# A change to a kernel

A Trainium2 kernel in Tile for eight cores. Each change is traced through the code before it is run; then its result is given, and at the end why.

## The inputs

From the reference program:

~~~python
D_MODEL = 2048
BATCH = 1
SEQ = 512
DEPTH = 1
EPS = 1e-6
GM_HEADS = 8
GM_HEAD_DIM = 128
GM_W = GM_HEADS * GM_HEAD_DIM
GM_CHUNK = 128
ML_HEADS = 4
ML_QK_DIM = 128
ML_V_DIM = 256
ML_QK_W = ML_HEADS * ML_QK_DIM
ML_W = ML_HEADS * ML_V_DIM
ML_CHUNK = 128
ML_CONV = 4
MIX_W = GM_W + ML_W
SPLITS = [GM_W, GM_W, ML_QK_W, ML_QK_W, ML_W, ML_W, ML_HEADS, ML_HEADS]
PROJ_W = sum(SPLITS)
PEER_HEADS = 8
PEER_QDIM = 128
PEER_HALF = PEER_QDIM // 2
N_KEYS = 128
N_EXPERTS = N_KEYS * N_KEYS
PEER_TOPK = 16
PEER_TOKENS = 128
kernel_name = "hymba_gmlp_mlstm_peer_layer"
_drawn_inputs = setup_float32
def setup_float32(seed: int = 0) -> dict:
    key = jax.random.key(0)
    ks = jax.random.split(key, 24)
    f32 = jnp.float32
    nrm = lambda k, shp, s: jax.random.normal(k, shp, f32) * s
    gain = lambda k, n: 1.0 + 0.02 * jax.random.normal(k, (n,), f32)
    tri = jnp.tril(jnp.ones((GM_CHUNK, GM_CHUNK), f32))
    return {
        "x": jax.random.normal(ks[0], (BATCH, SEQ, D_MODEL), f32),
        "norm1_g": gain(ks[1], D_MODEL),
        "w_in": nrm(ks[2], (D_MODEL, PROJ_W), D_MODEL ** -0.5),
        "gm_vnorm_g": gain(ks[3], GM_W),
        "w_spatial": nrm(ks[4], (GM_HEADS, GM_CHUNK, GM_CHUNK), 0.5 * GM_CHUNK ** -0.5) * tri,
        "b_spatial": 1.0 + 0.01 * jax.random.normal(ks[5], (GM_HEADS, GM_CHUNK), f32),
        "ml_conv_w": nrm(ks[6], (ML_CONV, 2 * ML_QK_W), ML_CONV ** -0.5),
        "ml_conv_b": nrm(ks[7], (2 * ML_QK_W,), 0.01),
        "ml_b_i": nrm(ks[8], (ML_HEADS,), 0.1),
        "ml_b_f": jnp.linspace(3.0, 6.0, ML_HEADS, dtype=f32) + nrm(ks[9], (ML_HEADS,), 0.1),
        "gm_out_g": gain(ks[10], GM_W),
        "ml_out_g": gain(ks[11], ML_W),
        "w_out": nrm(ks[12], (MIX_W, D_MODEL), MIX_W ** -0.5),
        "norm2_g": gain(ks[13], D_MODEL),
        "peer_wq": nrm(ks[14], (D_MODEL, PEER_HEADS * PEER_QDIM), D_MODEL ** -0.5),
        "peer_k1": nrm(ks[15], (PEER_HEADS, N_KEYS, PEER_HALF), PEER_HALF ** -0.5),
        "peer_k2": nrm(ks[16], (PEER_HEADS, N_KEYS, PEER_HALF), PEER_HALF ** -0.5),
        "peer_u": nrm(ks[17], (N_EXPERTS, D_MODEL), D_MODEL ** -0.5),
        "peer_v": nrm(ks[18], (N_EXPERTS, D_MODEL), (PEER_HEADS * PEER_TOPK) ** -0.5),
        "final_g": gain(ks[19], D_MODEL),
    }
def setup_float32(seed=0):
    import zlib
    import numpy as np
    out = dict(_drawn_inputs(seed))
    spreads = {}
    factors = {'gm_vnorm_g': 64.0,
     'b_spatial': 64.0,
     'ml_conv_b': 8.0,
     'ml_b_i': 64.0,
     'gm_out_g': 19.48,
     'ml_out_g': 18.525,
     'norm2_g': 32.398,
     'final_g': 8.401}
    for name, (base, spread) in spreads.items():
        noise = np.random.default_rng([zlib.crc32(name.encode()), seed]).standard_normal(out[name].shape)
        drawn = base * np.exp(spread * noise) if base else spread * noise
        out[name] = __import__('jax').numpy.asarray(drawn.astype(out[name].dtype))
    for name, factor in factors.items():
        out[name] = (out[name] * factor).astype(out[name].dtype)
    return out
def setup_inputs():
    return {k: jnp.asarray(v).astype(jnp.bfloat16) for k, v in setup_float32(0).items()}
~~~

## The kernel

This version passes the check below.

~~~python
import numpy as np
import concourse.bass as bass
from concourse import mybir
from concourse.kernels.custom_comms.mesh import tile_mesh_allgather_device, tile_mesh_alltoall_device, tile_mesh_einops_device
BF = mybir.dt.bfloat16
F32 = mybir.dt.float32
U16 = mybir.dt.uint16
AF = mybir.ActivationFunctionType
AL = mybir.AluOpType
AX = mybir.AxisListType
GROUPS = [list(range(8))]
ALL = ("core_a", "core_b", "hbm")
EPS = 1e-6
def input_shard_spec():
    return {
        "peer_u": (ALL, None),
        "peer_v": (ALL, None),
        "peer_wq": (None, ALL),
        "peer_k1": (ALL, None, None),
        "peer_k2": (ALL, None, None),
        "w_out": (None, ALL),
        "norm2_g": (ALL,),
        "w_spatial": (ALL, None, None),
        "b_spatial": (ALL, None),
        "gm_vnorm_g": (ALL,),
        "gm_out_g": (ALL,),
        "ml_out_g": (ALL,),
    }
def kernel(tc, ins, outs):
    nc = tc.nc
    pid = nc.partition_id()
    hid = pid // 2
    qcol = (pid % 2) * 512 + hid * 128
    x = ins["x"][0]
    out = outs[0][0]
    w_in = ins["w_in"]
    selh_np = np.zeros((8, 4, 128), np.float32)
    for c in range(8):
        selh_np[c, c // 2, :] = 1.0
    selh_d = nc.inline_tensor(selh_np, name="selh_tab")
    sel_np = np.zeros((128, 2, 32), np.float32)
    for p in range(128):
        sel_np[p, 0, p % 16] = 1.0
        sel_np[p, 1, 16 + p % 16] = 1.0
    sel_d = nc.inline_tensor(sel_np.reshape(128, 64), name="sel_tab")
    s2_np = np.zeros((128, 128), np.float32)
    for p in range(128):
        for m in range(128):
            s2_np[p, m] = 1.0 if p % 16 == m % 16 else 0.0
    s2_d = nc.inline_tensor(s2_np, name="s2_tab")
    def ag(dst, src):
        tile_mesh_allgather_device(tc, dst, src, "R p f -> S p R f", replica_groups=GROUPS)
    def bc(cc, n, dst, src, pat="R p f -> S p R f", sizes=None):
        inc = cc.remote_dma_broadcast_einops(dst, src, remote_sem=cc.sems[n], repeat=pat, sizes=sizes)
        return lambda: cc.wait_inc(cc.sems[n], inc, acquire=[dst])
    import contextlib
    with contextlib.ExitStack() as es:
        cst = es.enter_context(tc.sbuf_pool(name="cst", bufs=1))
        ps = es.enter_context(tc.psum_pool(name="ps", bufs=8))
        wkr = es.enter_context(tc.sbuf_pool(name="wkr", bufs=4))
        ring = es.enter_context(tc.sbuf_pool(name="ring", bufs=25))
        bigp = es.enter_context(tc.sbuf_pool(name="bigp", bufs=2))
        es.enter_context(tc.manual_schedule())
        def rt(shape, dt, name):
            return ring.tile(shape, dt, name=name, tag="ring")
        def ut(name):
            return rt([128, 2048], BF, name)
        def pt(shape, dt, name):
            return ps.tile(shape, dt, name=name, tag="ps")
        pha = contextlib.ExitStack()
        pa = pha.enter_context(tc.sbuf_pool(name="pa", bufs=1))
        wk = pha.enter_context(tc.sbuf_pool(name="wka", bufs=1))
        ident = cst.tile([128, 128], BF, name="ident")
        identf = cst.tile([128, 128], F32, name="identf")
        onesf = cst.tile([128, 128], F32, name="onesf")
        nc.vector.memset(onesf[:], 1.0)
        nc.gpsimd.affine_select(identf[:], onesf[:], [[-1, 128]], compare_op=AL.is_equal, fill=0.0, base=0, channel_multiplier=1)
        nc.vector.tensor_copy(ident[:], identf[:])
        onesb = pa.tile([128, 128], BF, name="onesb")
        nc.vector.memset(onesb[:], 1.0)
        warm = pa.tile([128, 512], BF, name="warm")
        nc.vector.memset(warm[:], 0.0)
        epsa = cst.tile([128, 1], F32, name="epsa")
        nc.vector.memset(epsa[:], EPS)
        mhalf = cst.tile([128, 4], F32, name="mhalf")
        nc.vector.memset(mhalf[:], -0.5)
        ecst = cst.tile([128, 16], F32, name="ecst")
        nc.vector.memset(ecst[:], float(np.e))
        small = pa.tile([32, 128], BF, name="small")
        nc.vector.memset(small[:], 0.0)
        g1r = pa.tile([16, 128], BF, name="g1r")
        nc.scalar.dma_start(g1r[:], ins["norm1_g"][:].rearrange("(k p) -> k p", p=128))
        bif = pa.tile([4, 2], BF, name="bif")
        nc.scalar.dma_start(bif[:, 0:1], ins["ml_b_i"][:].unsqueeze(1))
        nc.scalar.dma_start(bif[:, 1:2], ins["ml_b_f"][:].unsqueeze(1))
        nc.scalar.dma_start(small[0:1, :], ins["gm_out_g"][:].unsqueeze(0))
        nc.scalar.dma_start(small[1:2, :], ins["ml_out_g"][:].unsqueeze(0))
        nc.scalar.dma_start(small[4:5, :], ins["b_spatial"][:, :])
        xs = [ut(f"xs{i}") for i in range(4)]
        wmv = pa.tile([128, 16, 136], BF, name="wmv")
        wgv = rt([128, 16, 128], BF, "wgv")
        wqk = rt([128, 16, 128], BF, "wqk")
        wu = rt([128, 16, 128], BF, "wu")
        wo = rt([128, 16, 128], BF, "wo")
        wout = pa.tile([128, 16, 256], BF, name="wout")
        xres = pa.tile([128, 4, 256], BF, name="xres")
        def wload(dst, col):
            nc.sync.dma_start(dst, w_in[:, bass.ds(col, 128)].rearrange("(k p) c -> p k c", p=128))
        for i in range(4):
            nc.sync.dma_start(xs[i][:], x[i * 128:(i + 1) * 128, :])
            if i == 1:
                wload(wmv[:, :, 0:128], pid * 128 + 3072)
                nc.sync.dma_start(wmv[:, :, 128:136], w_in[:, 5120:5128].rearrange("(k p) c -> p k c", p=128))
        wload(wqk[:], qcol + 2048)
        wload(wo[:], pid * 128 + 4096)
        wload(wgv[:], pid * 128 + 1024)
        wload(wu[:], pid * 128)
        cw = ins["ml_conv_w"]
        nc.gpsimd.dma_start(small[8:12, :], cw[:, bass.ds(qcol, 128)])
        cb = ins["ml_conv_b"][:].unsqueeze(0)
        nc.gpsimd.dma_start(small[12:13, :], cb[:, bass.ds(qcol, 128)])
        nc.gpsimd.dma_start(small[2:4, :], ins["norm2_g"][:].rearrange("(p a) -> a p", a=2))
        selh = pa.tile([4, 128], F32, name="selh")
        nc.gpsimd.dma_start(selh[:], selh_d[bass.ds(pid, 1)].rearrange("a b c -> (a b) c"))
        wsp = pa.tile([128, 128], BF, name="wsp")
        nc.gpsimd.dma_start(wsp[:], ins["w_spatial"][0])
        gvbc = pa.tile([128, 128], BF, name="gvbc")
        nc.gpsimd.dma_start(gvbc[:], ins["gm_vnorm_g"][:].unsqueeze(0).to_broadcast([128, 128]))
        kk12 = pa.tile([128, 128], BF, name="kk12")
        nc.gpsimd.dma_start(kk12[:, 0:64], ins["peer_k1"][0])
        nc.gpsimd.dma_start(kk12[:, 64:128], ins["peer_k2"][0])
        iota128 = cst.tile([128, 128], BF, name="iota128")
        nc.gpsimd.iota(iota128[:], [[1, 128]], base=0, channel_multiplier=0, allow_small_or_imprecise_dtypes=True)
        def rsq(dst, src, scale, eps, n=4):
            t = wkr.tile([128, n], F32, name="rsq_t")
            nc.vector.tensor_scalar(t[:], src, scale, eps, op0=AL.mult, op1=AL.add)
            nc.gpsimd.tensor_tensor(dst, t[:], mhalf[:, 0:n], op=AL.pow)
        def rsq_act(dst, src, scale, bias):
            t = wkr.tile([128, 4], F32, name="rsqa_t")
            nc.scalar.activation(t[:], src, AF.Ln, scale=scale, bias=bias)
            nc.scalar.activation(dst, t[:], AF.Exp, scale=-0.5)
        uT = []
        un = {}
        def after(d, ins):
            tc.add_manual_dep(d.ins, ins.ins.name, mybir.DependencyInfo(mybir.DependencyClass.Sync, mybir.DependencyReason.DATA), reason="bulk load behind an exchange")
        def load_un(e, gate=None):
            un[e] = ut("un")
            d = nc.sync.dma_start(un[e][:], ins["peer_u"][e * 128:(e + 1) * 128, :])
            if gate is not None:
                after(d, gate)
        pend = []
        fst = [0]
        def fpe(n):
            for _ in range(n):
                e, hh = fst[0] // 2, fst[0] % 2
                if e > 15:
                    return
                fst[0] += 1
                if hh == 0:
                    uT.append(rt([128, 16, 128], BF, "uTe"))
                p = pt([128, 8, 128], BF, "ptu")
                for k in range(8):
                    nc.tensor.transpose(p[:, k, :], un[e][:].rearrange("p (r c a) -> p r a c", r=8, a=2)[:, (hh * 8 + k) // 2, k % 2], ident[:])
                pend.append((uT[e], hh, p))
        def fev(engs):
            for c in engs:
                if pend:
                    t, hh, p = pend.pop(0)
                    (nc.vector.tensor_copy if c == "v" else nc.scalar.copy)(t[:, hh * 8:hh * 8 + 8, :], p[:])
        def fill(engs):
            for c in engs:
                fpe(1)
                fev(c)
        nc.scalar.preload_act_table_set("natural_log_exp_and_others")
        p = pt([128, 512], F32, "pwarm")
        for _ in range(10):
            nc.tensor.matmul(p[:], warm[:, 0:128], warm[:], start=True, stop=True)
        g1T = pa.tile([128, 16], F32, name="g1T")
        p = pt([128, 16], BF, "pg1")
        nc.tensor.transpose(p[:], g1r[:], ident[0:16, 0:16])
        nc.vector.tensor_copy(g1T[:], p[:])
        xT = [rt([128, 4, 512], BF, f"xT{i}") for i in range(4)]
        ss1 = pa.tile([128, 4], F32, name="ss1")
        r1 = pa.tile([128, 4], F32, name="r1")
        junk = rt([128, 2048], BF, "junk")
        sst = pa.tile([128, 8], F32, name="sst")
        def proj(i, w, n, name, extra=()):
            p = pt([128, n], F32, name)
            for k in range(16):
                nc.tensor.matmul(p[:], xT[k // 4][:, k % 4, i * 128:(i + 1) * 128], w[:, k, :], start=(k == 0), stop=(k == 15))
                if k % 4 == 2 and k // 4 < len(extra):
                    extra[k // 4]()
            return p
        def sqs(i):
            nc.scalar.activation(junk[:], xs[i][:], AF.Square, accum_out=ss1[:, i:i + 1])
        def xtr(P):
            for m in range(4):
                p = pt([128, 4, 256], BF, "ptx")
                for ii in range(2):
                    for k in range(4):
                        nc.tensor.transpose(p[:, k, ii * 128:(ii + 1) * 128], xs[2 * P + ii][:, (4 * m + k) * 128:(4 * m + k + 1) * 128], ident[:])
                for k in range(4):
                    dst = xT[m][:, k, P * 256:(P + 1) * 256]
                    sc1 = g1T[:, 4 * m + k:4 * m + k + 1]
                    if m < 3 or P == 0:
                        nc.vector.tensor_scalar(dst, p[:, k, :], sc1, None, op0=AL.mult)
                    else:
                        nc.scalar.activation(dst, p[:, k, :], AF.Copy, scale=sc1)
        sqs(0)
        sqs(1)
        xtr(0)
        pmvs = [proj(i, wmv, 136, "pmv") for i in range(2)]
        sqs(2)
        sqs(3)
        xtr(1)
        rsq(r1[:], ss1[:], 1.0 / 2048, EPS)
        r1h = pa.tile([128, 4], F32, name="r1h")
        nc.vector.tensor_scalar(r1h[:], r1[:], 0.5, None, op0=AL.mult)
        nc.sync.dma_start(wout[:], ins["w_out"][:, :].rearrange("(k p) c -> p k c", p=128))
        nc.sync.dma_start(xres[:], x[:, bass.ds(pid * 256, 256)].rearrange("(i p) c -> p i c", p=128))
        for e in range(2):
            load_un(e)
        rhl = pa.tile([128, 2, 4], BF, name="rhl")
        nc.gpsimd.tensor_copy(rhl[:, 0], r1[:])
        nc.gpsimd.tensor_tensor(rhl[:, 1], r1[:], rhl[:, 0], op=AL.subtract)
        dg = wk.tile([128, 2, 4, 128], BF, name="dg")
        for z in range(2):
            nc.gpsimd.tensor_tensor(dg[:, z], ident[:].unsqueeze(1).to_broadcast([128, 4, 128]), rhl[:, z].unsqueeze(2).to_broadcast([128, 4, 128]), op=AL.mult)
        vml = pa.tile([128, 4, 129], BF, name="vml")
        nc.vector.memset(vml[:, :, 128:129], 1.0)
        gts = pa.tile([128, 4, 8], F32, name="gts")
        for i in range(4):
            p = pmvs[i] if i < 2 else proj(i, wmv, 136, "pmv")
            nc.vector.tensor_scalar(gts[:, i, :], p[:, 128:136], r1[:, i:i + 1], None, op0=AL.mult)
            nc.vector.tensor_scalar(vml[:, i, 0:128], p[:, 0:128], r1[:, i:i + 1], None, op0=AL.mult)
        biff = pa.tile([4, 2], F32, name="biff")
        nc.vector.tensor_copy(biff[:], bif[:])
        gth = pa.tile([128, 2, 4, 8], BF, name="gth")
        nc.vector.tensor_copy(gth[:, 0], gts[:])
        nc.vector.tensor_tensor(gth[:, 1], gts[:], gth[:, 0], op=AL.subtract)
        pq = pt([128, 512], F32, "pqk")
        def qk_mm(k0, k1):
            for k in range(k0, k1):
                nc.tensor.matmul(pq[:], wqk[:, k, :], xT[k // 4][:, k % 4, :], start=(k == 0), stop=(k == 15))
        qk_mm(0, 4)
        pgi = pt([4, 512], F32, "pgi")
        pgf = pt([4, 512], F32, "pgf")
        for dst, c in ((pgf, 4), (pgi, 0)):
            for i in range(4):
                for z in range(2):
                    nc.tensor.matmul(dst[:, i * 128:(i + 1) * 128], gth[:, z, i, c:c + 4], ident[:], start=(z == 0), stop=(z == 1))
        gr1 = rt([4, 2, 512], F32, "gr1")
        gr2 = rt([4, 2, 512], F32, "gr2")
        gr3 = rt([4, 2, 512], F32, "gr3")
        g_ab, g_mf, gF, gB, gA, gM = [g[:, z] for g in (gr1, gr2, gr3) for z in range(2)]
        nc.scalar.activation(g_ab, pgf[:], AF.Abs, bias=biff[:, 1:2])
        nc.scalar.activation(g_ab, g_ab, AF.Exp, scale=-1.0)
        nc.scalar.activation(g_ab, g_ab, AF.Ln, bias=1.0)
        nc.scalar.preload_act_table_set("exp_and_others")
        nc.vector.tensor_scalar(g_mf, pgf[:], biff[:, 1:2], 0.0, op0=AL.add, op1=AL.min)
        smT = pa.tile([128, 32], F32, name="smT")
        psm = pt([128, 32], BF, "psm")
        nc.tensor.transpose(psm[:, 0:13], small[0:13, :], ident[0:13, 0:13])
        nc.vector.tensor_copy(smT[:, 0:13], psm[:, 0:13])
        pR = pt([128, 512], F32, "pR")
        for z in range(2):
            nc.tensor.matmul(pR[:], onesb[:], dg[:, z].rearrange("p a b -> p (a b)"), start=(z == 0), stop=(z == 1))
        Rbc = pa.tile([128, 512], F32, name="Rbc")
        nc.scalar.copy(Rbc[:], pR[:])
        qk_mm(4, 16)
        nc.vector.tensor_tensor_scan(gB, g_mf, g_ab, 0.0, op0=AL.add, op1=AL.subtract)
        nc.vector.scalar_tensor_tensor(gA, pgi[:], biff[:, 0:1], gB, op0=AL.add, op1=AL.subtract)
        nc.vector.tensor_tensor_scan(gM, gA, gA, 0.0, op0=AL.max, op1=AL.max)
        nc.gpsimd.tensor_tensor(gF, gB, gM, op=AL.add)
        nc.gpsimd.tensor_scalar(gF, gF, -1.0, 26.0, op0=AL.mult, op1=AL.min)
        wsm = pa.tile([128, 128], BF, name="wsm")
        nc.gpsimd.affine_select(wsm[:], wsp[:], [[-1, 128]], compare_op=AL.is_ge, fill=0.0, base=0, channel_multiplier=1)
        gMs = rt([4, 2, 512], BF, "gMs")
        nc.scalar.copy(gMs[:, 0], gM)
        selhb = pa.tile([4, 128], BF, name="selhb")
        nc.vector.tensor_copy(selhb[:], selh[:])
        raw = wk.tile([128, 515], F32, name="raw")
        nc.vector.memset(raw[:, 0:3], 0.0)
        nc.vector.tensor_tensor(raw[:, 3:515], pq[:], Rbc[:], op=AL.mult)
        cvth = rt([128, 2, 512], F32, "cvth")
        nc.scalar.activation(cvth[:, 0], raw[:, 0:512], AF.Identity, scale=smT[:, 8:9], bias=smT[:, 12:13])
        nc.vector.tensor_tensor(gMs[:, 1], gM, gMs[:, 0], op=AL.subtract)
        for t in range(1, 4):
            nc.vector.scalar_tensor_tensor(cvth[:, 0], raw[:, t:t + 512], smT[:, 8 + t:9 + t], cvth[:, 0], op0=AL.mult, op1=AL.add)
        qkl = pa.tile([128, 512], BF, name="qkl")
        qkT = pa.tile([128, 2, 512], BF, name="qkT")
        sst_all = pa.tile([128, 8, 8], F32, name="sst_all")
        qk_all = bigp.tile([128, 8, 512], BF, name="qk_all", tag="big")
        ybig = bigp.tile([128, 2, 8, 512], BF, name="ybig", tag="big")
        cc1 = contextlib.ExitStack()
        cc = cc1.enter_context(tc.collective(replica_groups=GROUPS, shared_outs=[qk_all[:], sst_all[:], ybig[:]], sems=4))
        og = pa.tile([128, 4, 128], F32, name="og")
        def o_mm(i, extra=()):
            p = proj(i, wo, 128, "ppo", extra)
            nc.scalar.activation(og[:, i, :], p[:], AF.Tanh, scale=r1h[:, i:i + 1])
        o_mm(0)
        o_mm(1)
        nc.scalar.activation(gF, gF, AF.Exp)
        nc.scalar.activation(cvth[:, 1], cvth[:, 0], AF.Tanh, scale=0.5)
        pM = pt([128, 512], F32, "pM")
        for z in range(2):
            nc.tensor.matmul(pM[:], selhb[:], gMs[:, z], start=(z == 0), stop=(z == 1))
        pc = pt([128, 8], F32, "pc")
        def pcol(n, g, i):
            return lambda: nc.tensor.matmul(pc[:, n:n + 1], g[:, i * 128:(i + 1) * 128], selh[:, 0:1], start=True, stop=True)
        o_mm(2, [pcol(i, gA, i) for i in range(4)])
        o_mm(3)
        acol = pa.tile([128, 8], F32, name="acol")
        Wt = []
        def decay_w(j):
            n = 512 - 128 * j
            w_j = pa.tile([128, n], F32, name=f"W{j}")
            nc.vector.tensor_scalar(w_j[:], pM[:, 128 * j:512], acol[:, j:j + 1], 0.0, op0=AL.subtract, op1=AL.max)
            Wt.append(w_j)
        nc.vector.scalar_tensor_tensor(qkl[:], cvth[:, 1], 1.0, cvth[:, 0], op0=AL.add, op1=AL.mult)
        wait_qk = bc(cc, 3, qk_all[:], qkl[:])
        nc.vector.tensor_copy(acol[:, 0:4], pc[:, 0:4])
        for j in range(4):
            decay_w(j)
        for j in range(4):
            nc.scalar.activation(Wt[j][:], Wt[j][:], AF.Exp, scale=-1.0)
            nc.gpsimd.affine_select(Wt[j][:, 0:128], Wt[j][:, 0:128], [[1, 128]], compare_op=AL.is_ge, fill=0.0, base=0, channel_multiplier=-1)
        nc.scalar.preload_act_table_set("gelu_apprx_tanh_and_others")
        pws = pt([128, 2, 128], BF, "pws")
        nc.tensor.transpose(pws[:, 0], wsm[:], ident[:])
        nc.tensor.transpose(pws[:, 1], kk12[:], ident[:])
        wsT = pa.tile([128, 128], BF, name="wsT")
        kT12 = cst.tile([128, 128], BF, name="kT12")
        gv = pa.tile([128, 4, 128], F32, name="gv")
        gvg = pa.tile([128, 4, 128], F32, name="gvg")
        nml = pa.tile([128, 4, 128], F32, name="nml")
        Dc = pa.tile([128, 4], F32, name="Dc")
        Sb = []
        def sqa(y, i, dst):
            sq = wk.tile([128, 128], F32, name="sq", bufs=2)
            nc.scalar.activation(sq[:], y[:, i, :], AF.Square, accum_out=dst)
        def gv_mm(i):
            p = proj(i, wgv, 128, "pgv")
            nc.scalar.activation(gv[:, i, :], p[:], AF.Gelu_apprx_tanh, scale=r1[:, i:i + 1])
            jk = wk.tile([128, 128], F32, name="jk")
            nc.scalar.activation(jk[:], gv[:, i, :], AF.Square, accum_out=sst[:, i:i + 1])
            nc.gpsimd.tensor_tensor(gvg[:, i, :], gv[:, i, :], gvbc[:], op=AL.mult)
        for i in range(4):
            gv_mm(i)
        nc.scalar.copy(wsT[:], pws[:, 0])
        nc.scalar.copy(kT12[:], pws[:, 1])
        ug = pa.tile([128, 4, 128], F32, name="ug")
        def u_mm(i, extra=()):
            p = proj(i, wu, 128, "ppu", extra)
            nc.scalar.activation(ug[:, i, :], p[:], AF.Gelu_apprx_tanh, scale=r1[:, i:i + 1])
        wait_qk()
        qk_i = nc.vector.tensor_copy(qkT[:], qk_all[:, bass.ds(hid * 2, 2), :])
        for e in range(2, 5):
            load_un(e, qk_i)
        for j in range(4):
            n = 512 - 128 * j
            p = pt([128, n], F32, "pS")
            nc.tensor.matmul(p[:], qkT[:, 1, 128 * j:128 * j + 128], qkT[:, 0, 128 * j:512], start=True, stop=True)
            s_j = pa.tile([128, n], BF, name=f"S{j}")
            nc.vector.scalar_tensor_tensor(s_j[:], p[:], 0.25 * 128 ** -0.5, Wt[j][:], op0=AL.mult, op1=AL.mult)
            Sb.append(s_j)
        u_mm(0, [pcol(4 + i, gF, i) for i in range(4)])
        pns = []
        for i in range(4):
            p = pt([128, 129], F32, "pnum")
            for j in range(i + 1):
                nc.tensor.matmul(p[:], Sb[j][:, (i - j) * 128:(i - j + 1) * 128], vml[:, j, :], start=(j == 0), stop=(j == i))
            nc.vector.scalar_tensor_tensor(nml[:, i, :], og[:, i, :], 1.0, p[:, 0:128], op0=AL.add, op1=AL.mult)
            sqa(nml, i, sst[:, 4 + i:5 + i])
            pns.append(p)
        bc(cc, 0, sst_all[:], sst[:])()
        nc.vector.tensor_copy(acol[:, 4:8], pc[:, 4:8])
        for i in range(4):
            p = pns[i]
            nc.vector.scalar_tensor_tensor(Dc[:, i:i + 1], p[:, 128:129], -1.0, acol[:, 4 + i:5 + i], op0=AL.mult, op1=AL.max)
            dc_i = nc.vector.tensor_tensor(Dc[:, i:i + 1], p[:, 128:129], Dc[:, i:i + 1], op=AL.max)
        load_un(5, dc_i)
        u_mm(1)
        u_mm(2)
        u_mm(3)
        nc.scalar.preload_act_table_set("natural_log_exp_and_others")
        fpe(6)
        d2 = pa.tile([128, 4], F32, name="d2")
        nc.vector.scalar_tensor_tensor(d2[:], Dc[:], 4 * EPS * 256, Dc[:], op0=AL.mult, op1=AL.mult)
        sn2 = pa.tile([128, 4], F32, name="sn2")
        rn = pa.tile([128, 4], F32, name="rn")
        nc.vector.tensor_reduce(sn2[:], sst_all[:, bass.ds(hid * 2, 2), 4:8].rearrange("p r i -> p i r"), axis=AX.X, op=AL.add)
        nc.vector.tensor_tensor(sn2[:], sn2[:], d2[:], op=AL.add)
        rsq(rn[:], sn2[:], 1.0 / 256, 0.0)
        rv = pa.tile([128, 4], F32, name="rv")
        sv4 = pa.tile([128, 4], F32, name="sv4")
        sv_red = nc.vector.tensor_reduce(sv4[:], sst_all[:, :, 0:4].rearrange("p r i -> p i r"), axis=AX.X, op=AL.add)
        load_un(6, sv_red)
        load_un(7, sv_red)
        def head_norm(y, rr):
            yn = wk.tile([128, 4, 128], BF, name="yn", bufs=2)
            for i in range(4):
                if i < 2:
                    nc.vector.tensor_scalar(yn[:, i, :], y[:, i, :], rr[:, i:i + 1], None, op0=AL.mult)
                else:
                    nc.scalar.activation(yn[:, i, :], y[:, i, :], AF.Copy, scale=rr[:, i:i + 1])
            return yn
        def head_out(yn, gcol, nm):
            p = pt([128, 4, 128], BF, "pyt")
            for i in range(4):
                nc.tensor.transpose(p[:, i, :], yn[:, i, :], ident[:])
            yt = wk.tile([128, 512], BF, name="yt", bufs=2)
            nc.vector.tensor_scalar(yt[:], p[:].rearrange("p a b -> p (a b)"), gcol, None, op0=AL.mult)
            return bc(cc, 1 + nm, ybig[:, nm], yt[:])
        rsq_act(rv[:], sv4[:], 1.0 / 1024, epsa[:])
        ynm = head_norm(nml, rn)
        gvs = pa.tile([128, 4, 128], BF, name="gvs")
        wait_m = head_out(ynm, smT[:, 1:2], 1)
        nc.vector.tensor_tensor(gvs[:], gvg[:], rv[:].unsqueeze(2).to_broadcast([128, 4, 128]), op=AL.mult)
        fev("aa")
        pmx = pt([128, 4, 128], F32, "pmx")
        nc.tensor.matmul(pmx[:].rearrange("p a b -> p (a b)"), wsT[:], gvs[:].rearrange("p a b -> p (a b)"), start=True, stop=True)
        ygm = pa.tile([128, 4, 128], F32, name="ygm")
        ssg = pa.tile([128, 4], F32, name="ssg")
        rg = pa.tile([128, 4], F32, name="rg")
        for i in range(4):
            gm_i = nc.vector.scalar_tensor_tensor(ygm[:, i, :], pmx[:, i, :], smT[:, 4:5], ug[:, i, :], op0=AL.add, op1=AL.mult)
            sqa(ygm, i, ssg[:, i:i + 1])
        load_un(8, gm_i)
        rsq_act(rg[:], ssg[:], 1.0 / 128, epsa[:])
        fev("vv")
        ygn = head_norm(ygm, rg)
        fpe(4)
        wait_g = head_out(ygn, smT[:, 0:1], 0)
        fev("avav")
        fpe(3)
        fev("vava")
        wait_m()
        wait_g()
        cc1.close()
        x1 = cst.tile([128, 4, 256], F32, name="x1")
        pxs = [pt([128, 256], F32, "px1") for _ in range(4)]
        for i in range(4):
            nc.tensor.matmul(pxs[i][:], ident[:], xres[:, i, :], start=True, stop=False)
        wo_i = []
        for half in (1, 0):
            for i in range(4):
                for k in range(8):
                    d = nc.tensor.matmul(pxs[i][:], ybig[:, half, k, i * 128:(i + 1) * 128], wout[:, half * 8 + k, :], start=False, stop=(half == 0 and k == 7))
                wo_i.append(d)
            if half == 1:
                wq = rt([128, 16, 128], BF, "wq")
                after(nc.sync.dma_start(wq[:].rearrange("p (r a) c -> p r (a c)", a=2), ins["peer_wq"][:, :].rearrange("(r p a) c -> p r (a c)", p=128, a=2)), wo_i[0])
                load_un(9, wo_i[1])
                load_un(10, wo_i[1])
                load_un(11, wo_i[1])
                fill('av')
        ss2 = pa.tile([128, 4], F32, name="ss2")
        ss2_all = pa.tile([128, 8, 4], F32, name="ss2_all")
        h2T = bigp.tile([128, 2, 8, 512], BF, name="h2T", tag="big")
        cc2 = contextlib.ExitStack()
        cc = cc2.enter_context(tc.collective(replica_groups=GROUPS, shared_outs=[ss2_all[:], h2T[:]], sems=3))
        for i in range(4):
            jk = wk.tile([128, 256], F32, name="jk2", bufs=2)
            nc.scalar.activation(jk[:], pxs[i][:], AF.Square, accum_out=ss2[:, i:i + 1])
            nc.vector.tensor_copy(x1[:, i, :], pxs[i][:])
        bc(cc, 0, ss2_all[:], ss2[:])()
        fpe(4)
        s24 = pa.tile([128, 4], F32, name="s24")
        r2 = pa.tile([128, 4], F32, name="r2")
        s2_i = nc.vector.tensor_reduce(s24[:], ss2_all[:].rearrange("p r i -> p i r"), axis=AX.X, op=AL.add)
        load_un(12, s2_i)
        rsq_act(r2[:], s24[:], 1.0 / 2048, epsa[:])
        h2 = pa.tile([128, 4, 256], BF, name="h2")
        for i in range(4):
            if i % 2 == 0:
                nc.vector.tensor_scalar(h2[:, i, :], x1[:, i, :], r2[:, i:i + 1], None, op0=AL.mult)
            else:
                nc.scalar.activation(h2[:, i, :], x1[:, i, :], AF.Copy, scale=r2[:, i:i + 1])
        nc.scalar.preload_act_table_set("gelu_apprx_tanh_and_others")
        h2l = pa.tile([128, 2, 512], BF, name="h2l")
        waits = []
        for a in range(2):
            p = pt([128, 512], BF, "ph2")
            for i in range(4):
                nc.tensor.transpose(p[:, i * 128:(i + 1) * 128], h2[:, i, :].rearrange("p (c a) -> p a c", a=2)[:, a], ident[:])
            nc.vector.tensor_scalar(h2l[:, a, :], p[:], smT[:, 2 + a:3 + a], None, op0=AL.mult)
            waits.append(bc(cc, 1 + a, h2T[:, a], h2l[:, a, :]))
        fev("vava")
        fill("vavavav")
        for w in waits:
            w()
        cc2.close()
        KORD = [2 * r for r in range(8)] + [2 * r + 1 for r in range(8)]
        def h2k(kk):
            return h2T[:, kk % 2, kk // 2, :]
        pq = pt([128, 512], F32, "pqp")
        pu0 = pt([128, 512], F32, "pu0")
        for n, kk in enumerate(KORD):
            nc.tensor.matmul(pq[:], wq[:, kk, :], h2k(kk), start=(n == 0), stop=(n == 15))
            if n % 8 == 7:
                for m in range(n - 7, n + 1):
                    nc.tensor.matmul(pu0[:], uT[0][:, KORD[m], :], h2k(KORD[m]), start=(m == 0), stop=(m == 15))
        qpT = cst.tile([128, 512], BF, name="qpT")
        qp_done = nc.vector.tensor_copy(qpT[:], pq[:])
        sc = cst.tile([128, 2, 4, 128], F32, name="sc")
        def scores():
            for z in range(2):
                p = pt([128, 4, 128], F32, "psc")
                for i in range(4):
                    nc.tensor.matmul(p[:, i, :], qpT[64 * z:64 * z + 64, i * 128:(i + 1) * 128], kT12[64 * z:64 * z + 64, :], start=True, stop=True)
                nc.scalar.copy(sc[:, z], p[:])
        pha.close()
        pb = es.enter_context(tc.sbuf_pool(name="pb", bufs=1))
        wk = es.enter_context(tc.sbuf_pool(name="wkb", bufs=1))
        wk2 = es.enter_context(tc.sbuf_pool(name="wkc", bufs=2))
        for e in range(13, 16):
            load_un(e, qp_done)
        vs = []
        for e in range(16):
            v_e = ut("v_e")
            vs.append(v_e)
            if e < 8:
                d = nc.sync.dma_start(v_e[:], ins["peer_v"][e * 128:(e + 1) * 128, :])
                if e == 0:
                    tc.add_manual_dep(d.ins, qp_done.ins.name, mybir.DependencyInfo(mybir.DependencyClass.Sync, mybir.DependencyReason.DATA), reason="after the exchange")
            if e == 8:
                break
        act = pb.tile([128, 16, 512], BF, name="act")
        iota16 = cst.tile([128, 16], F32, name="iota16")
        nc.vector.tensor_copy(iota16[:], iota128[:, 0:16])
        def u_tile(j):
            p = pt([128, 512], F32, "pu")
            for kk in range(16):
                nc.tensor.matmul(p[:], uT[j][:, kk, :], h2k(kk), start=(kk == 0), stop=(kk == 15))
            nc.scalar.activation(act[:, j, :], p[:], AF.Gelu_apprx_tanh)
        def v_load():
            e = len(vs) - 1
            nc.sync.dma_start(vs[e][:], ins["peer_v"][e * 128:(e + 1) * 128, :])
            if e < 15:
                vs.append(rt([128, 2048], BF, "v_e"))
        NEG = -3.0e38
        def top16(vals, idxs, src, n):
            nc.vector.max(vals[:, 0:8], src)
            nc.vector.max_index(idxs[:, 0:8], vals[:, 0:8], src)
            rep = wk.tile([128, 256], F32, name="rep")
            nc.vector.match_replace(rep[:, 0:n], vals[:, 0:8], src, NEG)
            nc.vector.max(vals[:, 8:16], rep[:, 0:n])
            nc.vector.max_index(idxs[:, 8:16], vals[:, 8:16], rep[:, 0:n])
        Ls = [pb.tile([128, 2, 3, 16], BF, name=f"L{g}") for g in range(2)]
        Lrs = [pb.tile([128, 2, 3, 16], BF, name=f"Lr{g}") for g in range(2)]
        def route(i):
            L = Ls[i // 2][:, i % 2]
            v12 = wk.tile([128, 2, 16], F32, name="v12")
            ix = wk.tile([128, 2, 16], U16, name="ix")
            for z in range(2):
                top16(v12[:, z], ix[:, z], sc[:, z, i, :], 128)
            cand = wk.tile([128, 16, 16], F32, name="cand")
            nc.vector.tensor_tensor(cand[:], v12[:, 0].unsqueeze(2).to_broadcast([128, 16, 16]), v12[:, 1].unsqueeze(1).to_broadcast([128, 16, 16]), op=AL.add)
            sv = wk.tile([128, 16], F32, name="sv")
            pos = wk.tile([128, 16], U16, name="pos")
            top16(sv, pos, cand[:].rearrange("p a b -> p (a b)"), 256)
            sd = wk.tile([128, 16], F32, name="sd")
            nc.vector.tensor_scalar(sd[:], sv[:], sv[:, 0:1], None, op0=AL.subtract)
            ex = wk.tile([128, 16], F32, name="ex")
            nc.gpsimd.tensor_tensor(ex[:], ecst[:], sd[:], op=AL.pow)
            ixf = wk.tile([128, 2, 16], F32, name="ixf")
            nc.vector.tensor_copy(ixf[:], ix[:])
            rr = wk.tile([128, 2, 16], U16, name="rr")
            nc.vector.tensor_scalar(rr[:, 0], pos[:], 4, None, op0=AL.logical_shift_right)
            nc.vector.tensor_scalar(rr[:, 1], pos[:], 15, None, op0=AL.bitwise_and)
            rf = wk.tile([128, 2, 16], F32, name="rf")
            nc.vector.tensor_copy(rf[:], rr[:])
            for z in range(2):
                eq = wk.tile([128, 16, 16], F32, name="eq")
                nc.vector.tensor_tensor(eq[:], rf[:, z].unsqueeze(2).to_broadcast([128, 16, 16]), iota16[:].unsqueeze(1).to_broadcast([128, 16, 16]), op=AL.is_equal)
                nc.vector.tensor_tensor(eq[:], eq[:], ixf[:, z].unsqueeze(1).to_broadcast([128, 16, 16]), op=AL.mult)
                with nc.allow_low_precision(reason="indices below 128 are exact in bfloat16"):
                    nc.vector.tensor_reduce(L[:, z, :], eq[:], axis=AX.X, op=AL.add)
            zs = wk.tile([128, 2], F32, name="zs")
            nc.vector.tensor_reduce(zs[:, 0:1], ex[:], axis=AX.X, op=AL.add)
            nc.vector.reciprocal(zs[:, 1:2], zs[:, 0:1])
            nc.vector.tensor_scalar(L[:, 2, :], ex[:], zs[:, 1:2], None, op0=AL.mult)
        def send_lists(g):
            p = pt([16, 6, 128], BF, "pL")
            for c in range(6):
                nc.tensor.transpose(p[:, c, :], Ls[g][:, c // 3, c % 3, :], ident[:])
            Lt = wk.tile([16, 6, 128], BF, name="Lt")
            nc.scalar.copy(Lt[:], p[:])
            tile_mesh_alltoall_device(tc, Lrs[g][:].rearrange("p i c t -> p (i c) t"), Lt[:], "R k c (S t) -> S (R k) c t", replica_groups=GROUPS)
        ABs = {}
        def onehot(i):
            Lr = Lrs[i // 2][:, i % 2]
            A = wk.tile([128, 16, 128], BF, name="A")
            B = wk.tile([128, 16, 128], BF, name="B")
            nc.vector.tensor_tensor(A[:], iota128[:].unsqueeze(1).to_broadcast([128, 16, 128]), Lr[:, 0].unsqueeze(2).to_broadcast([128, 16, 128]), op=AL.is_equal)
            lf = wk.tile([128, 2, 16], F32, name="lf")
            nc.vector.tensor_copy(lf[:], Lr[:, 1:3])
            for t in range(16):
                nc.vector.tensor_scalar(B[:, t, :], iota128[:], lf[:, 0, t:t + 1], lf[:, 1, t:t + 1], op0=AL.is_equal, op1=AL.mult)
            ABs[i] = (A, B)
        Grs = [pb.tile([128, 8, 16, 16], BF, name=f"Gr{i}") for i in range(4)]
        def gmm(i):
            A, B = ABs[i]
            Gs = wk.tile([128, 8, 16, 16], BF, name="Gs")
            for q in range(4):
                p = pt([128, 4, 128], F32, "pG")
                for t in range(4):
                    nc.tensor.matmul(p[:, t, :], B[:, 4 * q + t, :], A[:, 4 * q + t, :], start=True, stop=True)
                nc.scalar.copy(Gs[:, :, :, 4 * q:4 * q + 4].rearrange("p s j t -> p t (s j)"), p[:])
            tile_mesh_alltoall_device(tc, Grs[i][:].rearrange("p r j t -> p r (j t)"), Gs[:].rearrange("p s j t -> p s (j t)"), replica_groups=GROUPS)
        def GA(i, j0, j1):
            a = act[:, j0:j1, i * 128:(i + 1) * 128].rearrange("p j (r t) -> p j r t", r=8)
            nc.vector.tensor_tensor(a, a, Grs[i][:, :, j0:j1, :].rearrange("p r j t -> p j r t"), op=AL.mult)
        nc.scalar.activation(act[:, 0, :], pu0[:], AF.Gelu_apprx_tanh)
        scores()
        route(0)
        route(1)
        for j in range(1, 6):
            u_tile(j)
            if j >= 3:
                fill('avav')
        send_lists(0)
        xo = pb.tile([128, 4, 256], F32, name="xo")
        tile_mesh_alltoall_device(tc, xo[:].rearrange("p i n -> p (i n)"), x1[:].rearrange("p i n -> p (i n)"), "R (S t) d -> S (R t) d", replica_groups=GROUPS)
        route(2)
        for j in range(6, 10):
            u_tile(j)
            v_load()
        onehot(0)
        gmm(0)
        route(3)
        onehot(1)
        for j in range(10, 12):
            u_tile(j)
            v_load()
        send_lists(1)
        u_tile(12)
        v_load()
        gmm(1)
        for j in range(13, 15):
            u_tile(j)
        v_load()
        onehot(2)
        GA(0, 0, 8)
        u_tile(15)
        nc.scalar.preload_act_table_set("natural_log_exp_and_others")
        gmm(2)
        GA(0, 8, 16)
        sel = cst.tile([128, 2, 32], BF, name="sel")
        selff = cst.tile([128, 64], F32, name="selff")
        nc.scalar.dma_start(selff[:], sel_d[:, :])
        s2m = cst.tile([128, 128], F32, name="s2m")
        nc.scalar.dma_start(s2m[:], s2_d[:, :])
        fgt = pb.tile([128, 256], BF, name="fgt")
        for q in range(8):
            nc.scalar.dma_start(fgt[16 * q:16 * q + 16, :], ins["final_g"][256 * q:256 * q + 256].unsqueeze(0).to_broadcast([16, 256]))
        onehot(3)
        nc.vector.tensor_copy(sel[:].rearrange("p a m -> p (a m)"), selff[:])
        vbig = bigp.tile([128, 4, 2048], BF, name="vbig", tag="big")
        ysbs = {}
        rvbs = {}
        pfs = {}
        def v_part(i, q):
            if q == 0:
                ysbs[i] = vbig[:, i % 2]
            if i == 3 and q == 3:
                for z in range(2):
                    c = 1536 + 256 * z
                    p = pt([128, 256], F32, "pvl")
                    for j in range(16):
                        nc.tensor.matmul(p[:], act[:, j, i * 128:(i + 1) * 128], vs[j][:, c:c + 256], start=(j == 0), stop=(j == 15))
                    nc.vector.tensor_copy(ysbs[i][:, c:c + 256], p[:])
                return
            p = pt([128, 512], F32, "pv")
            for j in range(16):
                nc.tensor.matmul(p[:], act[:, j, i * 128:(i + 1) * 128], vs[j][:, q * 512:(q + 1) * 512], start=(j == 0), stop=(j == 15))
            if q % 2 == 0:
                nc.vector.tensor_copy(ysbs[i][:, q * 512:(q + 1) * 512], p[:])
            else:
                nc.scalar.copy(ysbs[i][:, q * 512:(q + 1) * 512], p[:])
        def v_send(i, q0, q1):
            if i not in rvbs:
                rvbs[i] = vbig[:, 2 + i % 2]
            sl = slice(512 * q0, 512 * q1)
            if i < 3:
                tile_mesh_alltoall_device(tc, rvbs[i].rearrange("p (r n) -> p r n", r=8), ysbs[i], "R (S t) (c n) -> S (c t) R n", {"c": 8}, replica_groups=GROUPS)
            else:
                tile_mesh_alltoall_device(tc, rvbs[i][:, sl], ysbs[i][:, sl], "R (S t) d -> S (R t) d", replica_groups=GROUPS)
        def v_sum(i):
            yr = wk2.tile([128, 256], F32, name="yr")
            nc.vector.tensor_reduce(yr[:], rvbs[i].rearrange("p (r n) -> p n r", r=8), axis=AX.X, op=AL.add)
            nc.vector.tensor_tensor(yr[:], yr[:], xo[:, i, :], op=AL.add)
            pfs[i] = yr
        def v_red(i, q0, q1):
            if i not in pfs:
                pfs[i] = pt([128, 256], F32, "pf")
                nc.tensor.matmul(pfs[i][:], identf[:], xo[:, i, :], start=True, stop=False)
            for q in range(q0, q1):
                for z in range(2):
                    nc.tensor.matmul(pfs[i][32 * q:32 * q + 32, :], sel[:, z, :], rvbs[i][:, 512 * q + 256 * z:512 * q + 256 * z + 256], start=False, stop=(z == 1), tile_position=(0, 32 * q))
        fin = {}
        epst = cst.tile([128, 1], F32, name="epst")
        nc.vector.memset(epst[:], EPS)
        def final_a(i):
            jk = wk2.tile([128, 256], F32, name="jk3")
            ssf = wk2.tile([128, 1], F32, name="ssf")
            nc.scalar.activation(jk[:], pfs[i][:], AF.Square, accum_out=ssf[:])
            yf = wk2.tile([128, 256], F32, name="yf")
            nc.vector.tensor_tensor(yf[:], pfs[i][:], fgt[:], op=AL.mult)
            fin[i] = (yf, ssf)
        def final_b(i):
            yf, ssf = fin[i]
            p = pt([128, 1], F32, "pss")
            nc.tensor.matmul(p[:], s2m[:], ssf[:], start=True, stop=True)
            rf_ = wk2.tile([128, 2], F32, name="rfin")
            nc.scalar.activation(rf_[:, 0:1], p[:], AF.Ln, scale=1.0 / 2048, bias=epst[:])
            nc.scalar.activation(rf_[:, 1:2], rf_[:, 0:1], AF.Exp, scale=-0.5)
            of = wk2.tile([128, 256], BF, name="of")
            nc.vector.tensor_scalar(of[:], yf[:], rf_[:, 1:2], None, op0=AL.mult)
            oall = obig[:, i]
            pat = "R (a t) n -> S (R t) (a n)"
            if i < 3:
                tile_mesh_allgather_device(tc, oall, of[:], pat, {"t": 16}, replica_groups=GROUPS)
            else:
                bc(cl, 1, oall, of[:], pat, {"t": 16})()
                cl3.close()
            nc.sync.dma_start(out[128 * i:128 * i + 64, :], oall[0:64, :])
            nc.scalar.dma_start(out[128 * i + 64:128 * i + 128, :], oall[64:128, :])
        obig = bigp.tile([128, 4, 2048], BF, name="obig", tag="big")
        for i in range(4):
            for q in range(4):
                if q == 3 and i < 3:
                    GA(i + 1, 0, 8)
                    GA(i + 1, 8, 16)
                v_part(i, q)
                if i == 0 and q == 0:
                    gmm(3)
                if i > 0 and q == (0 if i == 3 else 1):
                    v_sum(i - 1)
                    final_a(i - 1)
                if i > 0 and q == (1 if i == 3 else 2):
                    final_b(i - 1)
                if i == 3 and q == 2:
                    v_send(3, 0, 3)
            if i < 3:
                v_send(i, 0, 4)
            else:
                cl3 = contextlib.ExitStack()
                cl = cl3.enter_context(tc.collective(replica_groups=GROUPS, shared_outs=[rvbs[3][:, 1536:], obig[:, 3]], sems=2))
                inc = cl.remote_dma_broadcast_einops(rvbs[3][:, 1536:], ysbs[3][:, 1536:], remote_sem=cl.sems[0], rearrange="R (S t) d -> S (R t) d")
                cl.wait_inc(cl.sems[0], inc, acquire=[rvbs[3][:, 1536:]])
        v_red(3, 0, 3)
        v_red(3, 3, 4)
        final_a(3)
        final_b(3)
~~~

## The check

Each version is built for the chip and then run in the instruction-level simulator with its race detector on. The run must end, and the outputs must be finite and agree with the reference within bounds. A version can fail by a data race, a semaphore race, a deadlock, NaN or inf, wrong values, a read of memory that it has not written, or a refusal by the build. The simulator fills memory that was never written with NaN and refuses most reads of bytes that still belong to an earlier tile. Tile gives a tile its slot at its first write; tiles of one tag take their slots in the order in which the code first writes them, while other ready work may be reordered; a deadlock over slots is found when the kernel is built.

## Change 1, to the kernel above

~~~diff
--- before.py
+++ after.py
@@ -148,12 +148,26 @@
             d = nc.sync.dma_start(un[e][:], ins["peer_u"][e * 128:(e + 1) * 128, :])
             if gate is not None:
                 after(d, gate)
+        def load_ub(e, gate):
+            un[e] = ut("unb")
+            v = un[e][:].rearrange("p (eb r i) -> p eb r i", eb=4, r=8)
+            for A in range(4):
+                for eb in range(4):
+                    r0 = e * 128 + 32 * eb
+                    d = nc.sync.dma_start(v[32 * A:32 * A + 32, eb], ins["peer_u"][r0:r0 + 32, :].rearrange("j (r A i) -> A j r i", A=4, i=64)[A])
+                    if A == 0 and eb == 0:
+                        after(d, gate)
+        def tr_ub(e):
+            t = rt([128, 16, 128], BF, "uTe")
+            uT.append(t)
+            for a in range(2):
+                nc.vector.transpose(t[:].rearrange("p (r a) (eb j) -> p a eb r j", a=2, eb=4)[:, a], un[e][:].rearrange("p (eb r i a) -> p a eb r i", eb=4, r=8, a=2)[:, a])
         pend = []
         fst = [0]
         def fpe(n):
             for _ in range(n):
                 e, hh = fst[0] // 2, fst[0] % 2
-                if e > 15:
+                if e > 12:
                     return
                 fst[0] += 1
                 if hh == 0:
@@ -514,8 +528,7 @@
         pb = es.enter_context(tc.sbuf_pool(name="pb", bufs=1))
         wk = es.enter_context(tc.sbuf_pool(name="wkb", bufs=1))
         wk2 = es.enter_context(tc.sbuf_pool(name="wkc", bufs=2))
-        for e in range(13, 16):
-            load_un(e, qp_done)
+        load_ub(13, qp_done)
         vs = []
         for e in range(16):
             v_e = ut("v_e")
@@ -593,12 +606,13 @@
             Lr = Lrs[i // 2][:, i % 2]
             A = wk.tile([128, 16, 128], BF, name="A")
             B = wk.tile([128, 16, 128], BF, name="B")
-            nc.vector.tensor_tensor(A[:], iota128[:].unsqueeze(1).to_broadcast([128, 16, 128]), Lr[:, 0].unsqueeze(2).to_broadcast([128, 16, 128]), op=AL.is_equal)
+            first = nc.vector.tensor_tensor(A[:], iota128[:].unsqueeze(1).to_broadcast([128, 16, 128]), Lr[:, 0].unsqueeze(2).to_broadcast([128, 16, 128]), op=AL.is_equal)
             lf = wk.tile([128, 2, 16], F32, name="lf")
             nc.vector.tensor_copy(lf[:], Lr[:, 1:3])
             for t in range(16):
                 nc.vector.tensor_scalar(B[:, t, :], iota128[:], lf[:, 0, t:t + 1], lf[:, 1, t:t + 1], op0=AL.is_equal, op1=AL.mult)
             ABs[i] = (A, B)
+            return first
         Grs = [pb.tile([128, 8, 16, 16], BF, name=f"Gr{i}") for i in range(4)]
         def gmm(i):
             A, B = ABs[i]
@@ -618,8 +632,6 @@
         route(1)
         for j in range(1, 6):
             u_tile(j)
-            if j >= 3:
-                fill('avav')
         send_lists(0)
         xo = pb.tile([128, 4, 256], F32, name="xo")
         tile_mesh_alltoall_device(tc, xo[:].rearrange("p i n -> p (i n)"), x1[:].rearrange("p i n -> p (i n)"), "R (S t) d -> S (R t) d", replica_groups=GROUPS)
@@ -627,7 +639,10 @@
         for j in range(6, 10):
             u_tile(j)
             v_load()
-        onehot(0)
+        tr_ub(13)
+        oh_i = onehot(0)
+        load_ub(14, oh_i)
+        load_ub(15, oh_i)
         gmm(0)
         route(3)
         onehot(1)
@@ -635,6 +650,8 @@
             u_tile(j)
             v_load()
         send_lists(1)
+        tr_ub(14)
+        tr_ub(15)
         u_tile(12)
         v_load()
         gmm(1)
~~~

### Trace

1. The hunks, in order.
 - New `load_ub`: a ring tile "unb" filled by 16 sync DMAs of [32, 8, 64], with one gate on the first. New `tr_ub`: a ring tile "uTe", appended to `uT` and filled by two `nc.vector.transpose`.
 - `fpe` now returns at `e > 12` instead of `e > 15`.
 - `load_un` for 13..15 becomes `load_ub(13, qp_done)`.
 - `onehot` returns its first instruction.
 - `if j >= 3: fill('avav')` is removed from the j = 1..5 loop.
 - `tr_ub(13)`, `load_ub(14)` and `load_ub(15)` go around `onehot(0)`.
 - `tr_ub(14)` and `tr_ub(15)` go after `send_lists(1)`.

2. `load_ub` shapes. The view "p (eb r i)" has eb=4, r=8, i=64, so 4·8·64 = 2048. `v[32*A:32*A+32, eb]` is [32, 8, 64]. The source rows r0..r0+31, split as (r A i) with A=4 and i=64, give 8·4·64 = 2048, and `[A]` is [32, 8, 64]. Shapes agree. The partition dim is dim 0 of the SBUF side and the innermost run is 64 contiguous elements. The 16 boxes (A, eb) cover 4 partition groups by 4 column groups, so all of "unb" is written.

3. `tr_ub` values. The input `[:, a]` is [128, 4, 8, 32] with innermost step 2; the output is [128, 4, 8, 32] in (eb, r, j). The Trainium skill states that the VectorE transpose works on 32×32 blocks, independently. Block (A, eb, r, a) sends partition 32A+j, element i to partition 32A+i, element j. Hence uT[32A+i, 2r+a, 32eb+j] is u[e·128+32eb+j, 256r+64A+2i+a]. The PE path gives, at partition c and kk = 2r+a, column 256r+2c+a; with c = 32A+i that is 256r+64A+2i+a. They match for A=0, i=0 and for A=3, i=31 (192+62 = 254 plus a). Both operands are bf16 in SBUF and start at partition 0.

4. Is `uT` still indexed correctly? `fpe` appends uT[e] at hh = 0, so it must already have reached e = 12 before `tr_ub(13)` appends. Count the halves issued: `fpe(6)` 6, `fpe(4)` 10, `fpe(3)` 13, `fill('av')` 15, `fpe(4)` 19, `fill("vavavav")` 26. That is 13 tiles, e = 0..12, complete. The three `tr_ub` calls append entries 13, 14 and 15 in that order, so the list positions are right.

5. The removed block also called `fev`. Did those calls carry anything besides e = 13..15? Each `fev` letter pops one entry of `pend`, if there is one. Issued/evacuated:
 - `fpe(6)`: 6/0.
 - `fev("aa")`: 6/2; `fev("vv")`: 6/4.
 - `fpe(4)`: 10/4; `fev("avav")`: 10/8.
 - `fpe(3)`: 13/8; `fev("vava")`: 13/12.
 - `fill('av')`: 15/14.
 - `fpe(4)`: 19/14; `fev("vava")`: 19/18.
 - `fill("vavavav")`, seven letters, each one issue and one pop: 26/25.
 One entry remains. Pops are from the front, so it is the 26th half, index 25: e = 12, hh = 1.

6. Who popped that entry before? At j = 3 the first letter of `fill('avav')` issued half 27 and popped half 26 into uT[12][:, 8:16]. That block is gone. A search of what follows finds no other `fev` or `fill`: after `fill("vavavav")` come, among others, `w()`, `scores`, `route`, `u_tile`, `v_load`, `send_lists`, `load_ub`, `tr_ub`, `onehot`, `gmm`, `GA`, and none touches `pend`. The transposes of half 26 land in PSUM and are never copied out.

7. Does anything read those bytes? `u_tile(12)` runs `for kk in range(16)` with `uT[j][:, kk, :]`, so kk = 8..15 reads uT[12][:, 8:16, :], 8·128·2 = 2048 bytes in each partition. The only writer for e = 12 is the `fev` copy of `t[:, hh * 8:hh * 8 + 8, :]`; hh = 0 wrote 0:8. `tr_ub` writes uT[13..15], not this tile. The tile did get its slot at the hh = 0 write, so the read resolves to an address whose upper half this tile never wrote. It holds either NaN fill or an earlier ring tile's bytes, and both are refused or poisonous. This is certain on every schedule.

8. Does a build-time fault come first, by slots? The ring has 25. Near `load_ub(13)` the holders are uT 0..12 (13), unb 13 and v 0..7 (8): 22. v8..v11 follow u_tile(6)..u_tile(9), after uses of uT 0..6 and later have been issued. uT13, unb14 and unb15 bring the sum to 29, less uT 0..9 (10). v12 and v13, then uT14 and uT15, make 33, less uT 0..11 and unb13 (13), which is 20. Every release needed belongs to instructions earlier in the code.

9. Is there a cycle through the new gates? The sync queue holds unb14 behind `oh_i`; `oh_i` sits on vector behind `tr_ub(13)`, which needs unb13's DMAs, queued earlier on sync behind `qp_done`. `oh_i` also needs the lists from `send_lists(0)`, placed before `route(2)`. v12 and later queue behind unb14, and only the v_part matmuls need them. No printed edge runs backwards.

10. Does only the first DMA's gate leave the other 15 unordered? Each writes a tracked tile, and Tile derives the slot waits and the waits of `tr_ub` from tile accesses. The gate only spaces out traffic, so no race arises from it.

11. The unread PSUM tile "ptu" of half 26: its last accessor is the transpose, so the slot is released after it and later `pt` calls are not starved.

12. Weighing. The layout change itself is exact, and slots and gates close. The deleted `fill('avav')` had a leftover duty: draining the last pending half of e = 12. Without it `u_tile(12)` reads half of uT[12] unwritten, deterministically. Any NaN in `act` would only follow from that read, so the forecast is a read of unwritten memory or of another tile's data.

Verdict before the run: it reads memory that it has not written, or goes out of bounds (chance of passing: 3 in 100).

### Result

The version read memory that it had not written, or went out of bounds.

~~~text
concourse.bass_interp.WorkerFailure: Worker process crashed during simulation: 1 (exit code 1), 2 (exit code 1), 3 (exit code 1), 4 (exit code 1), 5 (exit code 1), 6 (exit code 1), 7 (exit code 1), 8 (exit code 1)
Worker 1 raised RuntimeError: Attempt to read data for sbuf tensor uTe_1289 (id: 149) accessed memory that's potentially conflicting with
- un_360 (line 65, id: 45)
(The other workers' errors are in this exception's `raised`, and on stderr.)
~~~

## Trying a fix

Steps 5 to 7 found it. The refused read of `uTe_1289` (id 149) fits `u_tile(12)` reading the unwritten half of `uT[12]`. `un_360` (id 45, line 65) is the earlier `load_un` tile whose bytes remain. The lost `fev` pop must return; `j == 3` is its old place.

~~~diff
--- before.py
+++ after.py
@@ -633,4 +633,6 @@
         for j in range(1, 6):
             u_tile(j)
+            if j == 3:
+                fev('a')
         send_lists(0)
         xo = pb.tile([128, 4, 256], F32, name="xo")
~~~

One pop takes the only entry left, half 26, into `uT[12][:, 8:16]` on ScalarE before `u_tile(12)`, as the passing kernel did. `pend` is then empty with 26 halves issued and 26 copied. No tile is added to the ring or to PSUM. The risk left is a fault the refusal hid, in the block transposes or the strided loads of 13 to 15; steps 2, 3, 8 and 9 hold, so a pass is likely. Chance of passing: 87 in 100.

The patched version passed the check.

The pass confirms that restoring the lost pop is enough in the simulator; the patched version was not run on a chip. The patch cures the fault: the copy into `uT[12][:, 8:16]` is emitted again, on ScalarE, before `u_tile(12)`. It keeps the whole change and gives up nothing but the removal of that one copy. The pop could also stand right after `fill("vavavav")`, where the last half is already queued.

## Why change 1 failed

The rule that decides the case is the checker's refusal of bytes that still belong to an earlier tile. In the code, an entry left in `pend` is a copy that is never emitted, so no wait or schedule could supply it. Before the change, the calls for e = 13..15 protected these lines: they popped from the front and so drained the older half first.

A chip would be harmed (not run): the matmul would contract half of that expert block with stale bytes instead of transposed weights, giving wrong activations.

The trace in hindsight. Steps 5 to 7 decided it, and they hold. Step 7 left open NaN fill or an earlier ring tile; the message settles it as an earlier tile. The pass of the patched version supports, in the simulator, the layout of steps 2 and 3, the slots of step 8 and the gates of steps 9 and 10. The slot release of step 11 was argued for a tile nobody reads; the patched version reads it. No second fault showed.

To carry over. When a change adds, moves, shortens or removes calls that push to or pop from a software queue such as `pend`, recount pushes and pops to the end of the code, because a removed call may have been draining an entry queued earlier.
